# A change to a kernel

A Trainium2 kernel in Tile. Each change is traced through the code before it is run; then its result is given, and at the end why.

## The inputs

From the reference program:

~~~python
D_MODEL = 1024
BATCH = 1
SEQ = 512
DEPTH = 1
N_HEADS = 16
N_KV_HEADS = 2
GROUP = N_HEADS // N_KV_HEADS
HEAD_DIM = 64
WINDOW = 128
BLOCK = 128
ATTN_SCALE = 1.0 / math.sqrt(HEAD_DIM)
NEG_INF = -1e30
POOL_WINDOWS = (2, 4, 8, 16)
N_POOL_GROUPS = len(POOL_WINDOWS)
POOL_GROUP = 128
POOL_W = N_POOL_GROUPS * POOL_GROUP
Q_W = N_HEADS * HEAD_DIM
KV_W = N_KV_HEADS * HEAD_DIM
IN_W = Q_W + 2 * KV_W + POOL_W + 2 * D_MODEL
SPLITS = (Q_W, Q_W + KV_W, Q_W + 2 * KV_W, Q_W + 2 * KV_W + POOL_W, Q_W + 2 * KV_W + POOL_W + D_MODEL)
PEER_HEADS = 8
N_KEYS = 128
N_EXPERTS = N_KEYS * N_KEYS
D_KEY = 256
D_HALF = D_KEY // 2
PEER_TOPK = 16
PEER_CHUNK = 128
EPS = 1e-5
MIX_WIDTH = D_MODEL
RWKV_WIDTH = MIX_WIDTH // 2
RWKV_HEAD_DIM = 64
RWKV_HEADS = RWKV_WIDTH // RWKV_HEAD_DIM
RWKV_DECAY_LORA = 64
RWKV_AAA_LORA = 64
RWKV_GATE_LORA = 128
RWKV_GN_EPS = 64e-5
GLA_WIDTH = MIX_WIDTH - RWKV_WIDTH
GLA_HEADS = 4
GLA_DV = GLA_WIDTH // GLA_HEADS
GLA_DK = GLA_DV // 2
def setup_inputs(seed=0):
    out = dict(first_inputs(seed))
    for name, value in second_inputs(seed + 1).items():
        if name != "x":
            out[name + "_2"] = value
    return out
def setup_inputs(seed=0):
    import zlib
    import numpy as np
    out = dict(_drawn_inputs(seed))
    spreads = {}
    factors = {'attn_sinks': 7.405, 'rwkv_ln_b_2': 6.218, 'gla_a_up_2': 3.82, 'ple_gate_b_2': 8.0}
    for name, (base, spread) in spreads.items():
        noise = np.random.default_rng([zlib.crc32(name.encode()), seed]).standard_normal(out[name].shape)
        drawn = base * np.exp(spread * noise) if base else spread * noise
        out[name] = __import__('jax').numpy.asarray(drawn.astype(out[name].dtype))
    for name, factor in factors.items():
        out[name] = (out[name] * factor).astype(out[name].dtype)
    return out
~~~

## The kernel

This version passes the check below. Parts that the changes do not touch are left out, as marked.

~~~python
import math
from contextlib import ExitStack
import numpy as np
import concourse.bass as bass
import concourse.tile as tile
from concourse import mybir
F32 = mybir.dt.float32
F32R = mybir.dt.float32r
BF = mybir.dt.bfloat16
F16 = mybir.dt.float16
I32 = mybir.dt.int32
U32 = mybir.dt.uint32
AF = mybir.ActivationFunctionType
OP = mybir.AluOpType
AX = mybir.AxisListType
PSUM = bass.MemoryType.PSUM
DRAM = bass.MemoryType.DRAM
P = 128
T = 512
D = 1024
KD = D // P
NTMP = 5
WG = (4, 4, 5)
GAHEAD, PJ = 6, 2
KO = (4, 5, 6, 7, 0, 1, 2, 3)
NR = 1
GS = (2, 2, 1, 1)
SWC = lambda nc: nc.gpsimd.tensor_copy
ZP, OP_ = 2, 1
I16 = mybir.dt.int16
EB, QB, KB, ST = 2, 2, 2, 42
FA, GA1 = 1.0, 3
SCB = 3
SLK, GAB, VW, HB = -8, 8, 0.5, 6
G = 128
def unr(ap):
    return ap.bitcast(F32)
def drain(g):
    for _ in g:
        pass
class Kern:
    def __init__(self, ctx, tc, A, dbg=None):
        self.ctx, self.tc, self.nc, self.A, self.dbg = ctx, tc, tc.nc, A, dbg
        pool = lambda **kw: ctx.enter_context(tc.tile_pool(**kw))
        self.const = pool(name="const", bufs=1)
        self.wp = pool(name="wp", bufs=2)
        self.tmp = pool(name="tmp", bufs=2)
        self.res = pool(name="res", bufs=1)
        self.psum = pool(name="psum", bufs=4, space=PSUM)
        self.open_B()
        self.n = 0
        self.wx = None
    def open_B(self):
        self.Bst = ExitStack()
        self.B = self.Bst.enter_context(self.tc.tile_pool(name="B", bufs=1, side="right", reuse_waits="tile"))
        self.sq = self.B
    def open_A(self):
        self.Ast = ExitStack()
        self.Apool = self.Ast.enter_context(self.tc.tile_pool(name="A", bufs=1, side="right", reuse_waits="tile"))
    def dump(self, name, ap):
        if self.dbg and name in self.dbg:
            self.nc.sync.dma_start(self.dbg[name], ap)
    def mm(self):
        return self.psum.tile([P, 512], F32, name="mm", tag="mm", bufs=3)
    def aux(self):
        return self.psum.tile([P, 512], F32, name="aux", tag="aux", bufs=5)
    def split(self, src, hi, lo, eng=None):
        self.nc.scalar.copy(hi, src)
        (eng or self.nc.vector).tensor_tensor(lo, src, unr(hi), op=OP.subtract)
    def unit(self, src, kt, eng=None):
        nc = self.nc
        self.n += 1
        def buf(name, dt, base, extra):
            e = self.wx is not None and self.n % (base + extra) >= base
            p, n = (self.wx, extra) if e else (self.wp, base)
            return p.tile([P, 8, G], dt, name=name, tag=name, bufs=n)
        raw, hi, lo = buf("wraw", F32, 2, 2), buf("whi", F32R, 2, 1), buf("wlo", F32R, 2, 1)
        raw, hi, lo = raw[:, :kt], hi[:, :kt], lo[:, :kt]
        nc.sync.dma_start(raw, src)
        self.split(raw, hi, lo, eng)
        return hi, lo
    def mm3(self, ps, w, rhs, first=True, last=True, order=None):
        hi, lo = w
        kt = hi.shape[1]
        xh, xl = rhs
        n = 0
        for k in order or range(kt):
            wh, wl = hi[:, k], lo[:, k]
            for a, b in ((wh, xh(k)), (wh, xl(k)), (wl, xh(k))):
                n += 1
                self.nc.tensor.matmul(ps, a, b, start=first and n == 1, stop=last and n == 3 * kt)
    def dense(self, name, rhs, consume, groups=None, kt=KD):
        d = self.A[name]
        for g in (range(d.shape[0]) if groups is None else groups):
            ps = self.mm()
            self.mm3(ps, self.unit(d[g], kt), rhs)
            consume(g, ps)
    def rhs(self, hi, lo):
        return (lambda k: hi[:, k]), (lambda k: lo[:, k])
    def make_consts(self):
        nc, c = self.nc, self.const
        self.vec = c.tile([P, self.A["vecs"].shape[1]], F32, name="vec")
        nc.sync.dma_start(self.vec, self.A["vecs"])
        io = c.tile([P, P], I32, name="io")
        nc.gpsimd.iota(io, pattern=[[1, P]], base=0, channel_multiplier=-1)
        self.ident = c.tile([P, P], F32, name="ident")
        nc.vector.tensor_scalar(self.ident, io, 0.0, None, op0=OP.is_equal)
        self.ones = c.tile([P, P], F32, name="ones")
        nc.vector.memset(self.ones, 1.0)
        self.eps = {}
        for i, e in enumerate((1e-5, 1e-6, 64e-5)):
            t = c.tile([P, 1], F32, name=f"eps{i}")
            nc.vector.memset(t, e)
            self.eps[e] = t
    def v(self, name, k=None):
        o, n = VOFF[name]
        return self.vec[:, o:o + n] if k is None else self.vec[:, o + k:o + k + 1]
    def t(self):
        return self.tmp.tile([P, T], F32, name="t", tag="t", bufs=NTMP)
    def ssq(self, st, k, src, scale=None, sl=slice(0, T)):
        nc = self.nc
        n = "acc" if k == 0 else "sq" if k == KD - 1 else None
        if n and n not in st:
            st[n] = self.sq.tile([P, T], F32, name=n, tag=n, bufs=2)
        sq = (st[n] if n else self.t())[:, sl]
        if scale is None:
            nc.scalar.activation(sq, src, AF.Square)
        else:
            nc.scalar.activation(sq, src, AF.Square, scale=scale)
        if n is None:
            nc.vector.tensor_tensor(st["acc"][:, sl], st["acc"][:, sl], sq, op=OP.add)
    def ssum(self, st):
        ps = self.aux()
        self.nc.tensor.matmul(ps, self.ones, st["acc"], start=True, stop=False)
        self.nc.tensor.matmul(ps, self.ones, st["sq"], start=False, stop=True)
        return ps
    def rstd(self, st, eps, out):
        nc = self.nc
        ps = self.ssum(st)
        s = self.t()
        nc.scalar.activation(s, ps, AF.Sqrt, bias=self.eps[eps], scale=1.0 / D)
        nc.vector.reciprocal(out, s)
    def scols(self, st, th=slice(0, T)):
        n = (th.stop - th.start) // P
        ps = self.aux()[:, :2 * n].rearrange("p (b z) -> p b z", z=2)
        for b in range(n):
            tk = slice(th.start + b * P, th.start + b * P + P)
            self.nc.tensor.matmul(ps[:, b], st["acc"][:, tk], self.ones[:, :2], start=True, stop=False)
            self.nc.tensor.matmul(ps[:, b], st["sq"][:, tk], self.ones[:, :2], start=False, stop=True)
        return ps[:, :, 0]
    def rstd_cols(self, st, eps, th=slice(0, T)):
        return self.cols_rstd(self.scols(st, th), eps)
    def cols_rstd(self, ps, eps):
        nc = self.nc
        n = ps.shape[1]
        r = self.tmp.tile([P, 2, 4], F32, name="rcol", tag="rcol", bufs=4)
        nc.scalar.activation(r[:, 0, :n], ps, AF.Sqrt, bias=self.eps[eps], scale=1.0 / D)
        nc.vector.reciprocal(r[:, 1, :n], r[:, 0, :n])
        return r[:, 1, :n]
    def rstd_row(self, cols):
        n = cols.shape[1]
        ps = self.aux()
        for b in range(n):
            self.nc.tensor.transpose(ps[:, b * P:b * P + P], cols[:, b:b + 1].to_broadcast([P, P]), self.ident)
        return ps[:, :n * P]
    def block1(self):
        nc, tc = self.nc, self.tc
        st = ExitStack()
        p1 = self.c1 = st.enter_context(tc.tile_pool(name="b1", bufs=1))
        wk = st.enter_context(tc.tile_pool(name="b1w", bufs=2))
        xb = self.B.tile([P, 2, KD, T], F32R, name="xb", tag="B")
# ... lines 172 to 179 left out
        rs = p1.tile([P, T], F32, name="rs1")
        nc.scalar.copy(rs, self.rstd_row(self.rstd_cols(ss, 1e-5)))
        self.consts1()
        kv = p1.tile([P, 2, T], F32, name="kv")
        kz = p1.tile([P, 2, T], F32, name="kz")
        q = self.res.tile([P, KD, T], F32, name="q", tag="h")
        pz = p1.tile([P, 4, T], F32, name="pz")
        ya = self.Apool.tile([P, 2, KD, T], F32R, name="ya", tag="A")
        yah, yal = ya[:, 0], ya[:, 1]
        def zout(dst, m):
            f = AF.Identity if m < 14 else AF.Sigmoid
            def out(_, ps):
                t = self.t()
                nc.vector.tensor_tensor(t, ps, rs, op=OP.mult)
                nc.scalar.activation(dst, t, f, bias=self.v("b_in", m))
            return out
        X = self.rhs(xh, xl)
# ... lines 197 to 204 left out
        pf = p1.tile([P, 2, 4, T], F32R, name="pf", tag="t2")
        sgs, sga, t2 = {}, [], []
        def gate(m):
            sgs[m] = wk.tile([P, T], F32, name="sg", tag="sg", bufs=GA1 + 1)
            self.dense("w_in", X, zout(sgs[m], m + 22), [m + 22])
        def pool_up(m):
            if not t2:
                t2.append(p1.tile([P, KD, T], F32, name="t2", tag="t2"))
            self.dense("w_pool_up", self.rhs(*yp), lambda _, ps: nc.vector.tensor_tensor(
                t2[0][:, m], sgs.pop(m), ps, op=OP.mult), [m], 4)
        def gate_a(m):
            if not sga:
                sga.append(p1.tile([P, KD, T], F32, name="sga", tag="yp"))
            self.dense("w_in", X, zout(sga[0][:, m], m + 14), [m + 14])
# ... lines 219 to 234 left out
        def aout(m, ps):
            t = self.t()
            nc.vector.tensor_tensor(t, sga[:, m], ps, op=OP.mult)
            nc.gpsimd.tensor_tensor(t, t, t2[:, m], op=OP.add)
            self.split(t, mh[:, m], ml[:, m])
        self.dense("w_attn_up", self.rhs(yah, yal), aout)
        h = self.res.tile([P, KD, T], F32, name="h", tag="h")
        xg = self.Apool.tile([P, 2, KD, T], F32R, name="xg", tag="A")
        ss = {}
        def hout(m, ps):
            x = self.t()
            nc.sync.dma_start(x, self.A["xT"][:, m])
            nc.vector.tensor_tensor(h[:, m], x, ps, op=OP.add)
            f = self.t()
            nc.scalar.activation(f, h[:, m], AF.Copy, scale=self.v("ln_ffn_g", m))
            self.split(f, xg[:, 0, m], xg[:, 1, m])
            self.ssq(ss, m, h[:, m])
# ... lines 252 to 254 left out
    def attention(self, wk, kv, kz, q, yah, yal):
        nc = self.nc
        vt = wk.tile([P, 4, P], F32, name="vt", bufs=1)
        ps = self.aux().rearrange("p (b c) -> p b c", b=4)
# ... lines 259 to 263 left out
        S = {}
        def weights(b, hg):
            nk = P if b == 0 else 2 * P
            k0 = 0 if b == 0 else (b - 1) * P
            s = S[b, hg] = wk.tile([P, 2, 2, 2 * P], F32, name="sc", tag="sc", bufs=3)
# ... lines 269 to 273 left out
            for r in range(2):
                nc.vector.scalar_tensor_tensor(
                    s[:, r, :, :nk], pr[r][:, :, :nk], 0.125,
                    self.amask[:, None, 2 * P - nk:].to_broadcast([P, 2, nk]),
                    op0=OP.mult, op1=OP.add)
            mx = wk.tile([P, 2, 2], F32, name="mx", tag="mx")
            ng = wk.tile([P, 2, 2], F32, name="ng", tag="ng")
            sm = wk.tile([P, 2, 2], F32, name="sm", tag="sm")
            es = wk.tile([P, 2, 2], F32, name="es", tag="es")
            rc = wk.tile([P, 2, 2], F32, name="rc", tag="rc")
# ... lines 284 to 286 left out
            nc.vector.tensor_scalar(ng, mx, -1.0, None, op0=OP.mult)
            nc.vector.tensor_tensor(es, sk, mx, op=OP.subtract)
            for r in range(2):
                for i in range(2):
# ... lines 291 to 295 left out
            for r in range(2):
                nc.vector.tensor_tensor(s[:, r, :, :nk], s[:, r, :, :nk],
                                        rc[:, r, :, None].to_broadcast([P, 2, nk]), op=OP.mult)
        def apply(b, hg):
            nk = P if b == 0 else 2 * P
# ... lines 301 to 304 left out
            for r in range(2):
# ... lines 306 to 309 left out
                pT = wk.tile([P, 2, 2 * P], F32, name="pT", tag="pT", bufs=3)
# ... lines 311 to 324 left out
    def pooling(self, p1, pz, th, tl, yp):
        nc = self.nc
        sp = p1.tile([P, 4, T], F32, name="sp", tag="yp")
# ... lines 328 to 335 left out
        def mix():
            hi, lo = self.unit(self.A["w_pool_grp"], 4)
            for j in range(4):
                f, s, x = self.t(), sp[:, j], pz[:, j]
                n = 2 << j
                nc.vector.scalar_tensor_tensor(f, s, 1.0 / n, x, op0=OP.mult, op1=OP.subtract)
                nc.vector.tensor_tensor(f[:, :n], s[:, :n], self.icnt[:, :n], op=OP.mult)
                nc.vector.tensor_tensor(f[:, :n], f[:, :n], x[:, :n], op=OP.subtract)
                self.split(f, th[:, j], tl[:, j])
            y = p1.tile([P, 2, 4, T], F32R, name="yp", tag="yp")
# ... lines 346 to 354 left out
    def consts1(self):
        nc, c = self.nc, self.c1
        self.sink = c.tile([P, 2, 8], F32, name="sink")
# ... lines 358 to 360 left out
        rel = self.t()[:, :2 * P]
        nc.gpsimd.iota(rel, pattern=[[-1, 2 * P]], base=P, channel_multiplier=1,
                       allow_small_or_imprecise_dtypes=True)
        self.amask = c.tile([P, 2 * P], F32, name="amask")
# ... lines 365 to 368 left out
        self.icnt = c.tile([P, 16], F32, name="icnt")
        t = c.tile([P, 16], F32, name="cnt")
        nc.gpsimd.iota(t, pattern=[[1, 16]], base=1, channel_multiplier=0, allow_small_or_imprecise_dtypes=True)
        nc.vector.reciprocal(self.icnt, t)
    def peer(self, h, xg, ss):
        nc, tc = self.nc, self.tc
        A = self.A
        NB = 3
        ND, T0 = NB * P, P
        TG, NT = 16, NB * P // 16
        GA = GAHEAD
        st = ExitStack()
        px = st.enter_context(tc.tile_pool(name="px", bufs=1))
        dr = st.enter_context(tc.tile_pool(name="dr", bufs=1, space=DRAM))
        Gd = dr.tile([16, P, NT, 8, TG], F32, name="Gd")
        gad = [dr.tile([P, 8, ND], F32, name=f"gad{n}") for n in range(GA - 1)]
        xtd = px.tile([P, KD, P], F32, name="xtd")
        gid = px.tile([P, P], I32, name="gid")
        gat = px.tile([P, P], F32, name="gat")
        pga = st.enter_context(tc.tile_pool(name="pga", bufs=1, reuse_waits="tile"))
        def ga_tile():
            return pga.tile([P, ND], F32, name="ga", tag="ga", bufs=GAB)
        e = ExitStack()
        pe = e.enter_context(tc.tile_pool(name="pe", bufs=1))
        rt1 = e.enter_context(tc.tile_pool(name="rt1", bufs=2))
        rt0 = e.enter_context(tc.tile_pool(name="rt0", bufs=1))
        skT = pe.tile([P, 16, P], F32, name="skT")
# ... lines 396 to 399 left out
        cst = pe.tile([P, 2, 15, P], F16, name="cst")
        for r_ in range(1, 16):
            nc.gpsimd.memset(cst[:, 0, r_ - 1], float(starts[r_]))
        nc.gpsimd.iota(cst[:, 1], pattern=[[1, 15], [0, P]], base=1, channel_multiplier=0,
                       allow_small_or_imprecise_dtypes=True)
        idn = {}
        for n in (-1, 16, 8, 5, 4, 3, 2, 1):
            idn[n] = pe.tile([P, P], F16, name=f"idn{n}")
            nc.vector.tensor_scalar(idn[n], self.ident, float(-n), None, op0=OP.mult)
        id1 = idn[-1]
        iox = pe.tile([P, P, 8], F16, name="iox")
        nc.gpsimd.iota(iox, pattern=[[1, P], [0, 8]], base=0, channel_multiplier=0,
                       allow_small_or_imprecise_dtypes=True)
        rc = self.rstd_cols(ss, 1e-5)
        row = self.rstd_row(rc)
        xb = self.B.tile([P, 2, KD, T], F32R, name="xb2", tag="B")
        xh, xl = xb[:, 0], xb[:, 1]
        for c in range(2):
            ps = self.aux().rearrange("p (k d) -> p k d", k=4)
            for k in range(4 * c, 4 * c + 4):
                f = self.t()
                nc.vector.scalar_tensor_tensor(f, h[:, k], self.v("ln_ffn_g", k), row, op0=OP.mult, op1=OP.mult)
                self.split(f, xh[:, k], xl[:, k], nc.gpsimd)
                nc.tensor.transpose(ps[:, k % 4], f[:, :P], self.ident)
            nc.scalar.copy(xtd[:, 4 * c:4 * c + 4], ps)
        sv = [(rt0 if b == 0 else pe).tile([P, 8, 2, 16], F32, name=f"sv{b}") for b in range(4)]
        siu = [(rt0 if b == 0 else pe).tile([P, 8, 2, 16], U32, name=f"siu{b}") for b in range(4)]
        sc0 = rt0.tile([P, 16, P], F32, name="sc0")
        def top16(rt, v, i, s, n):
            s2 = rt.tile([P, P], F32, name="s2", tag="s2", bufs=4)[:, :n]
            nc.vector.max(v[:, 0:8], s)
            nc.vector.max_index(i[:, 0:8], v[:, 0:8], s)
            nc.vector.match_replace(s2, v[:, 0:8], s, -3e38)
            nc.vector.max(v[:, 8:16], s2)
            nc.vector.max_index(i[:, 8:16], v[:, 8:16], s2)
        def stage1(b, m, s):
            top16(rt0 if b == 0 else rt1, sv[b][:, m // 2, m % 2], siu[b][:, m // 2, m % 2], s, P)
        def qout(m, ps):
            qt = self.t()
            nc.scalar.copy(qt, ps)
            p2 = self.aux().rearrange("p (b k) -> p b k", b=4)
            for b in range(4):
                nc.tensor.matmul(p2[:, b], qt[:, b * P:(b + 1) * P], skT[:, m], start=True, stop=True)
            sc = rt1.tile([P, 3, P], F32, name="sc", tag="sc", bufs=SCB)
            for b in range(4):
                nc.scalar.activation(sc0[:, m] if b == 0 else sc[:, b - 1], p2[:, b], AF.Copy, scale=rc[:, b:b + 1])
            for b in range(1, 4):
                stage1(b, m, sc[:, b - 1])
# ... lines 448 to 450 left out
        gp_ = g_st.enter_context(tc.tile_pool(name="gst", bufs=2, side="right", reuse_waits="tile"))
        def route(b):
            s, rt = sv[b], rt0 if b == 0 else rt1
            cd = rt.tile([P, 8, 50], F32, name="cd", tag="cd", bufs=1)
            for a, n in enumerate(lens[:8]):
                nc.vector.tensor_tensor(cd[:, :, starts[a]:starts[a] + n], s[:, :, 1, :n],
                                        s[:, :, 0, a:a + 1].to_broadcast([P, 8, n]), op=OP.add)
            nc.vector.tensor_tensor(cd[:, :, 42:], s[:, :, 0, 8:], s[:, :, 1, 0:1].to_broadcast([P, 8, 8]), op=OP.add)
            fv = rt.tile([P, 8, 16], F32, name="fv", tag="fv")
            fi = rt.tile([P, 8, 16], U32, name="fi", tag="fi")
            for hh in range(8):
                top16(rt, fv[:, hh], fi[:, hh], cd[:, hh], 50)
            f16 = rt.tile([P, P], F16, name="f16", tag="f16")
            nc.vector.tensor_copy(f16.rearrange("p (k h) -> p k h", h=8), fi.rearrange("p h k -> p k h"))
            sf = rt.tile([P, 2, 16, 8], F16, name="sf", tag="sf", bufs=1)
            df = rt.tile([P, 2, 15, 8], F16, name="df", tag="df", bufs=1)
            nc.vector.tensor_copy(sf, siu[b].rearrange("p h z r -> p z r h"))
            nc.vector.tensor_tensor(df, sf[:, :, 1:], sf[:, :, :15], op=OP.subtract)
            ge = rt1.tile([P, 16, P], F16, name="ge", tag="ge", bufs=2)
            nc.vector.tensor_tensor(ge[:, 1:], cst[:, 0], f16[:, None].to_broadcast([P, 15, P]), op=OP.is_le)
            pb = self.aux()[:, :P]
            nc.tensor.matmul(pb, id1, f16, start=True, stop=False)
            for r_ in range(1, 16):
                nc.tensor.matmul(pb, idn[lens[r_ - 1]], ge[:, r_], start=False, stop=r_ == 15)
            b16 = rt.tile([P, P], F16, name="b16", tag="b16")
            nc.scalar.copy(b16, pb)
            gb = rt1.tile([P, 16, P], F16, name="gb", tag="ge", bufs=2)
            nc.vector.tensor_tensor(gb[:, 1:], cst[:, 1], b16[:, None].to_broadcast([P, 15, P]), op=OP.is_le)
            terms = []
            for z, x in ((0, ge), (1, gb)):
                x4 = x.rearrange("p r (k h) -> p r k h", h=8)
                nc.vector.tensor_copy(x4[:, 0], sf[:, z, 0, None].to_broadcast([P, 16, 8]))
                nc.vector.tensor_tensor(x4[:, 1:], x4[:, 1:], df[:, z, :, None].to_broadcast([P, 15, 16, 8]), op=OP.mult)
                terms.append([x[:, r_] for r_ in range(16)])
            g = gat if b == 0 else rt.tile([P, P], F32, name="gg", tag="gg")
            g3 = g.rearrange("p (k h) -> p h k", h=8)
            sm = rt.tile([P, 8], F32, name="sm8", tag="sm8")
            nc.vector.tensor_tensor(g3, fv, fv[:, :, 0:1].to_broadcast([P, 8, 16]), op=OP.subtract)
            nc.scalar.activation(g3, g3, AF.Exp)
            nc.vector.tensor_reduce(sm, g3, axis=AX.X, op=OP.add)
            nc.vector.reciprocal(sm, sm)
            nc.vector.tensor_tensor(g3, g3, sm[:, :, None].to_broadcast([P, 8, 16]), op=OP.mult)
            return terms, g
        def table(b, terms, g, between):
            rt = rt1
            ps = self.aux().rearrange("p (c t) -> p c t", c=4)
            for z in range(2):
# ... lines 498 to 500 left out
            ijT = rt.tile([P, 2, P], F16, name="ijT", tag="ijT")
            gs = rt.tile([P, 2, P], F32, name="gs", tag="gs", bufs=1)
            gp = rt.tile([P, 2, P], F16, name="gp", tag="gp")
            nc.scalar.copy(ijT, ps[:, 0:2])
            nc.scalar.activation(gs[:, 0], ps[:, 2], AF.Copy, scale=float(2 ** 14))
            nc.vector.tensor_copy(gp[:, 0], gs[:, 0])
            nc.vector.tensor_copy(gs[:, 1], gp[:, 0])
            nc.vector.tensor_tensor(gp[:, 1], gs[:, 0], gs[:, 1], op=OP.subtract)
            for u in range(P // TG):
                stg = gp_.tile([P, P, TG], F32, name="stg", tag="stg", bufs=2)
                for t8 in range(0, TG, 8):
                    tk = slice(u * TG + t8, u * TG + t8 + 8)
                    oi = gp_.tile([P, P, 8], F16, name="oi", tag="oi")
                    oj = gp_.tile([P, P, 8], F16, name="oj", tag="oj")
                    j1 = gp_.tile([P, 2, P, 8], F16, name="j1", tag="j1")
                    nc.vector.tensor_tensor(oi, iox, ijT[:, 0, None, tk].to_broadcast([P, P, 8]), op=OP.is_equal)
                    nc.vector.tensor_tensor(oj, iox, ijT[:, 1, None, tk].to_broadcast([P, P, 8]), op=OP.is_equal)
                    nc.vector.tensor_tensor(j1[:, 0], oj, gp[:, 0, None, tk].to_broadcast([P, P, 8]), op=OP.mult)
                    (nc.gpsimd if (u * 2 + t8 // 8) % PJ == 0 else nc.vector).tensor_tensor(j1[:, 1], oj, gp[:, 1, None, tk].to_broadcast([P, P, 8]), op=OP.mult)
                    for t4 in range(0, 8, 4):
                        ps = self.aux().rearrange("p (t i) -> p t i", t=4)
                        for t in range(4):
                            for z in range(2):
                                nc.tensor.matmul(ps[:, t], j1[:, z, :, t4 + t], oi[:, :, t4 + t],
                                                 start=z == 0, stop=z == 1)
                        nc.scalar.activation(stg[:, :, t8 + t4:t8 + t4 + 4].rearrange("p i t -> p t i"), ps, AF.Copy,
                                             scale=2.0 ** -14)
                    between()
# ... lines 529 to 531 left out
        X = ((lambda k: xh[:, k, T0:]), (lambda k: xl[:, k, T0:]))
        def u_tile(n, out):
            ps = self.mm()[:, :ND]
            self.mm3(ps, self.unit(A["uT"][n], KD, nc.gpsimd), X)
            nc.scalar.activation(out, ps, AF.Gelu)
        def ahead(n):
            ga, n = ga_tile(), (n + 8) % (GA * 8)
            u_tile(n, ga)
            if n < 8:
                kept.append(ga)
            else:
                nc.sync.dma_start(gad[n // 8 - 1][:, n % 8], ga)
        kept = []
        def first(b):
# ... lines 546 to 554 left out
            fj = rt0.tile([P, P], F32, name="fj")
# ... lines 556 to 560 left out
        def between():
            nonlocal steps, units
            steps += 1
            if steps in (8, 24):
                routed[steps // 16 + 2] = route(steps // 16 + 2)
            if steps > 32 and steps % 2:
                next(rest, None)
            while units < steps * (GA * 8 - HB) / 48:
                ahead(units)
                units += 1
# ... lines 571 to 579 left out
        pl = l.enter_context(tc.tile_pool(name="pl", bufs=2, reuse_waits="tile"))
        pg = l.enter_context(tc.tile_pool(name="pg", bufs=2, reuse_waits="tile"))
        pw = l.enter_context(tc.tile_pool(name="pw", bufs=2, side="right", reuse_waits="tile"))
        self.wx = l.enter_context(tc.tile_pool(name="wx", bufs=1, reuse_waits="tile"))
        yg = pg.tile([P, D], F32, name="yg", bufs=1)
        ag = pg.tile([P, P], F32, name="ag", bufs=1)
# ... lines 586 to 592 left out
        def dep(i, after):
            tc.add_manual_dep(i.ins, after.ins.name, mybir.DependencyInfo(
                mybir.DependencyClass.Sync, mybir.DependencyReason.DATA), reason="pace")
        def gather(after):
            z, n = gq.pop(0)
            r = pg.tile([P, D], F32, name="gr", tag="gr", bufs=6)
            dep(nc.gpsimd.indirect_dma_start(out=r, out_offset=None, in_=(A["u"], A["v"])[z],
                                             in_offset=bass.IndirectOffsetOnAxis(ap=gid[:, n:n + 1], axis=0)), after)
            held.append((z, n, r))
        def use(after):
# ... lines 603 to 608 left out
            if z == 0:
                jk = pg.tile([P, D], BF, name="jk", tag="jk", bufs=1)
# ... lines 611 to 620 left out
        def pace(w, ins):
            nonlocal done, step
            step += w
            while done < total * step / steps and gq:
                if len(held) > 3:
                    use(ins)
                gather(ins)
                done += 1
        for gi in range(16):
            gt = pl.tile([P, NT, 8, TG], F32, name="gt", tag="gt", bufs=2)
            W = []
            nc.sync.dma_start(gt, Gd[gi])
            for i in range(8):
# ... lines 634 to 641 left out
                wh = pw.tile([P, ND], F32R, name="wh", tag="wh", bufs=8)
                wl = pw.tile([P, ND], F32R, name="wl", tag="wl", bufs=8)
# ... lines 644 to 649 left out
            Y = ((lambda k: W[k][0]), (lambda k: W[k][1]))
# ... lines 651 to 672 left out
    def consts2(self):
        nc, c = self.nc, self.c2
        dif = self.t()[:, :P]
        nc.gpsimd.iota(dif, pattern=[[1, P]], base=0, channel_multiplier=-1, allow_small_or_imprecise_dtypes=True)
        self.bones = c.tile([P, P], F32, name="bones")
        self.bonesx = c.tile([P, P], F32, name="bonesx")
        self.bsel = c.tile([P, 2], F32, name="bsel")
# ... lines 680 to 684 left out
        m = self.smask = c.tile([P, 2, 2, P], BF, name="smask")
        for d, z, op in ((0, 0, OP.is_gt), (0, 1, OP.is_ge), (1, 0, OP.is_lt), (1, 1, OP.is_le)):
            nc.vector.tensor_scalar(m[:, d, z], dif, 0.0, None, op0=op)
        pi, ti, xr = (self.t().bitcast(I32)[:, :P] for _ in range(3))
        nc.gpsimd.iota(pi, pattern=[[0, P]], base=0, channel_multiplier=1)
        nc.gpsimd.iota(ti, pattern=[[1, P]], base=0, channel_multiplier=0)
        nc.vector.tensor_tensor(xr, pi, ti, op=OP.bitwise_xor)
        xf = self.t()[:, :P]
        nc.vector.tensor_copy(xf, xr)
        self.lev = c.tile([P, 7, P], BF, name="lev")
        self.part(xf, self.lev, range(8))
        self.lev0 = c.tile([P, 2, P], BF, name="lev0")
# ... lines 697 to 703 left out
    def part(self, x, out, lv):
        nc = self.nc
        for i in range(len(lv) - 1):
            t = self.t()[:, :P]
            nc.vector.tensor_scalar(t, x, float(2 ** lv[i]), None, op0=OP.is_ge)
            nc.vector.scalar_tensor_tensor(out[:, i], x, float(2 ** lv[i + 1]), t, op0=OP.is_lt, op1=OP.mult)
    def start2(self):
        nc = self.nc
        x2 = self.B.tile([P, 2, KD, T], F32R, name="x2", tag="B")
        gg = self.tmp.tile([P, KD], F32, name="gg2", tag="gg2", bufs=1)
        nc.vector.tensor_tensor(gg, self.v("ln_final_g"), self.v("norm_mix_pre"), op=OP.mult)
        s1, s2 = {}, {}
        def take(h, k):
            self.scale_split(h[:, k], gg[:, k:k + 1], x2[:, 0, k], x2[:, 1, k])
            self.ssq(s1, k, h[:, k])
            self.ssq(s2, k, h[:, k], scale=self.v("ln_final_g", k))
        self.s2 = (x2, s1, s2)
        return take
    def scale_split(self, src, scale, hi, lo):
        self.nc.scalar.activation(hi, src, AF.Copy, scale=scale)
        self.nc.vector.scalar_tensor_tensor(lo, src, scale, unr(hi), op0=OP.mult, op1=OP.subtract)
    def block2(self, h, out):
        nc, tc = self.nc, self.tc
        A = self.A
        x2, s1, s2 = self.s2
        st = ExitStack()
        dr = st.enter_context(tc.tile_pool(name="dr2", bufs=1, space=DRAM))
        hd = dr.tile([P, KD, T], F32, name="hd")
        mx = ExitStack()
        m1 = mx.enter_context(tc.tile_pool(name="m1", bufs=1, reuse_waits="tile"))
        self.c2 = m1
        gx = ExitStack()
        wk = gx.enter_context(tc.tile_pool(name="glap", bufs=1, reuse_waits="tile"))
        rr = wk.tile([P, T], F32, name="rr")
        rkv = m1.tile([P, 12, T], F32, name="rkv")
        r1 = rkv[:, 11]
        c1 = self.rstd_cols(s1, 1e-5)
        ps = self.scols(s2)
        cc = wk.tile([P, 2, 4], F32, name="cc")
# ... lines 743 to 751 left out
        X = self.rhs(x2[:, 0], x2[:, 1])
        wlo, glo, alo = (m1.tile([P, T], F32, name=n) for n in ("wlo", "glo", "alo"))
        lw = m1.tile([P, 3, 512], F32, name="lora")
        nc.sync.dma_start(lw, A["lora"])
        def prep_tiles(pool):
            return tuple(pool.tile([P] + x, F32, name="rw_" + n) for n, x in
                         (("kk", [T]), ("b", [T]), ("F", [2, 4, P + 1]), ("D", [2, 4, P + 1])))
        self.prep_tiles = [prep_tiles(m1)]
        def padded(ps):
            z = wk.tile([P, T + 2], F32, name="zp", tag="zp", bufs=2)
            nc.gpsimd.memset(z[:, 0:1], 0.0)
            nc.gpsimd.memset(z[:, T + 1:], 0.0)
            nc.vector.tensor_tensor(z[:, 1:T + 1], ps, rr, op=OP.mult)
            return z
        def shift(m, ps, out):
            z = padded(ps)
            s = self.t()
            nc.gpsimd.tensor_tensor(s, z[:, :T], z[:, 2:], op=OP.add)
            nc.vector.scalar_tensor_tensor(s, s, 0.5, z[:, 1:T + 1], op0=OP.mult, op1=OP.subtract)
            nc.vector.scalar_tensor_tensor(out, s, self.v("rwkv_mu", m), z[:, 1:T + 1], op0=OP.mult, op1=OP.add)
        def conv(m, ps, out):
            z = padded(ps)
            t = self.t()
            nc.scalar.activation(t, z[:, 1:T + 1], AF.Copy, scale=self.v("gla_conv", 8 + m))
            nc.vector.scalar_tensor_tensor(t, z[:, :T], self.v("gla_conv", m), t, op0=OP.mult, op1=OP.add)
            nc.vector.scalar_tensor_tensor(out, z[:, 2:], self.v("gla_conv", 16 + m), t, op0=OP.mult, op1=OP.add)
# ... lines 778 to 781 left out
        F = next(gates)
        W2 = lambda n, b=1: wk.tile([P, 2, T], F32, name=n, tag=n, bufs=b)
        H = [{} for _ in range(4)]
# ... lines 785 to 807 left out
        def rkvin(j):
            self.dense("w_in_2", X, lambda _, ps: shift(3 + j, ps, rkv[:, j]), [3 + j])
# ... lines 810 to 814 left out
        def hout():
            for j in range(KD):
                nc.vector.scalar_tensor_tensor(h[:, j], h[:, j], self.v("ln_final_g", j), r1, op0=OP.mult, op1=OP.mult)
                nc.sync.dma_start(hd[:, j], h[:, j])
                yield 1
# ... lines 820 to 828 left out
        for hd_ in range(4):
# ... lines 830 to 833 left out
            for _ in self.gla(wk, hd_, z["q"], z["k"], z["v"], z["g"], F, levi, y):
# ... lines 835 to 837 left out
                if hd_ == 0 and next(hout, None) is None and not y:
                    y.append(self.res.tile([P, KD, T], F32, name="ymix", tag="h"))
# ... lines 840 to 854 left out
        self.wk2 = ex.enter_context(tc.tile_pool(name="rwo", bufs=1, reuse_waits="tile"))
        with tc.tile_pool(name="rwp", bufs=1, side="right", reuse_waits="tile") as wk:
            self.ar = wk.tile([P, 2, 2, 2, P], F32, name="rc_AR")
# ... lines 858 to 861 left out
        fy = self.fy = st.enter_context(tc.tile_pool(name="fy", bufs=1, side="right", reuse_waits="tile"))
        yx = fy.tile([P, 2, KD, T], F32R, name="fp1", tag="fp1")
        self.wx = ex.enter_context(tc.tile_pool(name="wx2", bufs=1, side="right", reuse_waits="tile"))
# ... lines 865 to 873 left out
        for m, ps in enumerate(p0):
# ... lines 875 to 880 left out
    def bsum(self, src, ones=None):
        ps = self.aux()
        self.nc.tensor.matmul(ps, self.bones if ones is None else ones, src, start=True, stop=True)
        return ps
    def head_rstd(self, sq, lowest=None, eps=None, scale=1.0):
        nc = self.nc
        ps = self.aux()[:, :8].rearrange("p (b z) -> p b z", z=2)
        for b in range(4):
            nc.tensor.matmul(ps[:, b], sq[:, b * P:b * P + P], self.bsel, start=True, stop=True)
        r = self.tmp.tile([P, 2, 4, 2], F32, name="hcol", tag="hcol", bufs=2)
# ... lines 891 to 895 left out
        nc.vector.reciprocal(r[:, 1], r[:, 0])
        nc.scalar.copy(sq.rearrange("p (b z c) -> p b z c", b=4, z=2), r[:, 1, :, :, None].to_broadcast([P, 4, 2, 64]))
        ps = self.aux()
        for b in range(4):
            nc.tensor.transpose(ps[:, b * P:b * P + P], sq[:, b * P:b * P + P], self.ident)
        return ps
    def rwkv(self, wk, sets, lw, wlo, glo, alo):
        W, GAP = WG[:2]
# ... lines 904 to 925 left out
    def rwkv_prep(self, wk, w, lw, wlo, alo, glo=None):
# ... lines 927 to 930 left out
        ps = self.aux()
        nc.tensor.matmul(ps, lw[:64, 1, cs], alo[:64], start=True, stop=True)
        nc.scalar.activation(b, ps, AF.Sigmoid, bias=self.v("rwkv_a0", hp))
# ... lines 934 to 956 left out
        CD = math.exp(-0.5)
        fac = self.tmp.tile([P, 2, 3], F32, name="rw_fac", tag="rw_fac", bufs=3)
# ... lines 959 to 966 left out
    def rwkv_out(self, w, lw, glo):
# ... lines 968 to 970 left out
        S = {}
        for step in range(4):
            for d in range(2):
# ... lines 974 to 984 left out
                s1 = wk.tile([P, 64], F32, name="rw_S", tag=f"rw_S{d}", bufs=2)
# ... lines 986 to 998 left out
        ps = self.bsum(y)
# ... lines 1000 to 1006 left out
        ps = self.head_rstd(sq, eps=64e-5, scale=1.0 / 64)
# ... lines 1008 to 1010 left out
        ps = self.aux()
        nc.tensor.matmul(ps, lw[:, 2, cs], glo, start=True, stop=True)
        nc.vector.tensor_tensor(y, y, ps, op=OP.mult)
    def rwkv_chunk(self, wk, c, w):
        nc = self.nc
        r, kk, b, k2, v, Ea, Eb, y = (w[n] for n in ("r", "kk", "b", "k", "v", "Ea", "Eb", "y"))
        tk = slice(c * P, c * P + P)
        C4 = lambda n, b=WG[0]: wk.tile([P, 4, P], F32, name=n, tag=n, bufs=b)
# ... lines 1019 to 1021 left out
        Aa = wk.tile([P, 2, P], F32, name="rc_A", tag="rc_A", bufs=1)
        Ar = wk.tile([P, 2, P], F32, name="rc_Ar", tag="rc_Ar", bufs=WG[0])
        BK = wk.tile([P, 2, 2, P], F32, name="rc_BK", tag="rc_BK", bufs=1)
        AR = self.ar
# ... lines 1026 to 1037 left out
        S = wk.tile([P, 2, P], F32, name="rc_S", tag="rc_S", bufs=WG[0])
        sb = wk.tile([P, 2, 2, P], F32, name="rc_sb", tag="rc_sb", bufs=WG[0])
        sk = wk.tile([P, 2, 2, 2, P], F32, name="rc_sk", tag="rc_sk", bufs=1)
# ... lines 1041 to 1054 left out
        vt = wk.tile([P, P], F32, name="rc_vt", tag="rc_vt", bufs=WG[0])
        bk = C4("rc_bk")
        bt, kt = (bk[:, 0], bk[:, 1]), (bk[:, 2], bk[:, 3])
        R = wk.tile([P, 2, 2, P], F32, name="rc_R", tag="rc_R", bufs=WG[0])
        R4 = R.rearrange("p h d (x c) -> p (h d x) c", x=2)
        ps = v4(self.aux())
# ... lines 1061 to 1066 left out
        ps = v4(self.aux())
# ... lines 1068 to 1071 left out
        ps = v4(self.aux())
# ... lines 1073 to 1078 left out
        py = self.aux()[:, :P]
# ... lines 1080 to 1083 left out
        A = wk.tile([P, 2, P], F32, name="rc_At", tag="rc_At", bufs=WG[0])
        Ap = wk.tile([P, 2, P], F32, name="rc_Ap", tag="rc_Ap", bufs=WG[0])
        BB = wk.tile([P, 2, 2, P], F32, name="rc_B", tag="rc_B", bufs=WG[0])
        Sl = wk.tile([P, 2, P], F32, name="rc_SL", tag="rc_SL", bufs=WG[0])
# ... lines 1088 to 1092 left out
        for l in range(1, 7):
# ... lines 1094 to 1110 left out
            Z = Ap
# ... lines 1112 to 1120 left out
        TT = (A, BB[:, 0])
# ... lines 1122 to 1138 left out
        PH = self.wk2.tile([P, 2, 64], F32, name="rc_PH", tag="rc_PH", bufs=WG[2])
        PS = self.wk2.tile([P, 2, 64], F32, name="rc_PS", tag="rc_PS", bufs=WG[2])
        RH = self.wk2.tile([P, 2, P], F32, name="rc_RH", tag="rc_RH", bufs=WG[2])
# ... lines 1142 to 1148 left out
    def gla_gates(self, wk, lw, alo):
        nc = self.nc
        F = wk.tile([P, 4, T + 1], F32, name="gl_F")
        nc.gpsimd.memset(F[:, :, 0:1], 0.0)
        yield F
        x = wk.tile([P, 5 * T], F32, name="gl_x", tag="gl_sc", bufs=1)
# ... lines 1155 to 1169 left out
    def gla(self, wk, hd, qd, kd, v, g, gates, levi, yo):
        nc = self.nc
        W = lambda n, b=1: wk.tile([P, T], F32, name=n, tag=n, bufs=b)
        F = gates[:, hd]
# ... lines 1174 to 1176 left out
        vt = wk.tile([P, 4, P], F32, name="gl_vt", tag="gl_vt", bufs=2)
        ps = self.aux().rearrange("p (b t) -> p b t", b=4)
# ... lines 1179 to 1182 left out
        sf = wk.tile([P, 5 * T], F32, name="gl_sc", tag="gl_sc", bufs=1)
        sc = sf[:, :4 * T].rearrange("p (b t) -> p b t", b=4)
        acc = sf.rearrange("p (b x) -> p b x", b=4)[:, :, :P]
        ps = self.aux().rearrange("p (b t) -> p b t", b=4)
# ... lines 1187 to 1190 left out
        for l in range(9):
            s = 1 << l
            nb = T // (2 * s)
            E = W("gl_E", EB)
            vb = lambda x: x.rearrange("p (n s) -> p n s", n=nb)
            L, R = slice(0, s), slice(s, 2 * s)
# ... lines 1197 to 1200 left out
            Q, K = W("gl_Q", QB), W("gl_K", KB)
# ... lines 1202 to 1229 left out
        ps = self.aux()[:, :8].rearrange("p (b z) -> p b z", z=2)
        for b in range(4):
            nc.tensor.matmul(ps[:, b], sq[:, b * P:b * P + P], self.ones[:, :2], start=True, stop=True)
        r = self.tmp.tile([P, 2, 4], F32, name="rcol", tag="rcol", bufs=4)
        nc.scalar.activation(r[:, 0], ps[:, :, 0], AF.Sqrt, bias=self.eps[1e-6], scale=1.0 / P)
        def norm():
            nc.vector.reciprocal(r[:, 1], r[:, 0])
            yield 1
            nc.vector.scalar_tensor_tensor(o, o, self.v("gla_norm", 0), self.rstd_row(r[:, 1]),
                                           op0=OP.mult, op1=OP.mult)
            nc.vector.tensor_tensor(yo[0][:, 4 + hd], o, g, op=OP.mult)
# ... lines 1241 to 1244 left out
    def post(self, h, name, y, row, th, then, add=None):
        nc = self.nc
        for k in range(KD):
            t = self.f1.tile([P, T // 2], F32, name="pt", tag="pt", bufs=4)
            nc.vector.scalar_tensor_tensor(t, y[:, k, th], self.v(name, k), row, op0=OP.mult, op1=OP.mult)
            (add[k % 2] if add else nc.gpsimd).tensor_tensor(h[:, k, th], h[:, k, th], t, op=OP.add)
            then(k)
    def post_row(self, st, th):
        return self.rstd_row(self.rstd_cols(st, 1e-6, th))
    def tail(self, hd, yx, p0, out):
        nc, tc, A = self.nc, self.tc, self.A
        st = ExitStack()
        f1 = self.f1 = st.enter_context(tc.tile_pool(name="f1", bufs=1, side="right", reuse_waits="tile"))
        self.sq = f1
        half = [slice(0, T // 2), slice(T // 2, T)]
        part = lambda i, n=8: (self.fy if i == 1 else f1).tile([P, 2, n, T], F32R, name=f"fp{i}", tag=f"fp{i}")
        x = f1.tile([P, 2, KD, T], F32R, name="fx", tag="fx")
        ev = f1.tile([P, 4, T], F32, name="ev")
        y = f1.tile([P, KD, T], F32, name="y1", tag="fp2")
        h = self.res.tile([P, KD, T], F32, name="h2", tag="h")
        for k in range(KD):
            nc.sync.dma_start(h[:, k], hd[:, k])
        R = lambda x, sl=slice(0, T): ((lambda k: x[:, 0, k, sl]), (lambda k: x[:, 1, k, sl]))
        def keep(y, st, m, ps, sl):
            nc.scalar.copy(y[:, m, sl], ps[:, sl])
            self.ssq(st, m, ps[:, sl], sl=sl)
        def load_p(name, tag, pool=f1):
            ph = pool.tile([P, 2, 2, T], F32R, name=name, tag=tag)
            for k in range(2):
                t = self.t()
                nc.sync.dma_start(t, A["pT"][:, k])
                self.split(t, ph[:, 0, k], ph[:, 1, k])
            return ph
        def experts(ms, dst, ph):
            for m in ms:
                ps = self.mm()
                raw, hi, lo = (f1.tile([P, 2, G], d, name=n, tag=n, bufs=2)
                               for n, d in (("er", F32), ("eh", F32R), ("el", F32R)))
                nc.sync.dma_start(raw, A["ple_proj"][m])
                self.split(raw, hi, lo)
                self.mm3(ps, (hi, lo), R(ph))
                nc.scalar.copy(dst[:, m % 4], ps)
        def norm_split(pre, sums, th):
            last = []
            def f(k):
                self.scale_split(h[:, k, th], self.v(pre, k), x[:, 0, k, th], x[:, 1, k, th])
                sq = f1.tile([P, T // 2], F32, name="ps", tag="ps", bufs=4)
                nc.scalar.activation(sq, h[:, k, th], AF.Square)
                if k % 2 == 0:
                    last.append(sq)
                    return
                nc.gpsimd.tensor_tensor(sq, sq, last.pop(), op=OP.add)
                for b in range(2):
                    nc.tensor.matmul(sums[:, b], sq[:, b * P:b * P + P], self.ones[:, :2],
                                     start=k == 1 and b == 0, stop=k == KD - 1 and b == 1)
# ... lines 1300 to 1308 left out
        rr = f1.tile([P, T], F32, name="rr2")
# ... lines 1310 to 1319 left out
        for th, row, sm in zip(half, rows, sums):
# ... lines 1321 to 1325 left out
        NF = 22
        fs = [None] * 3
        def ffn(m, pg, pu, th):
            i = m // 8
            if fs[i] is None:
                fs[i] = part(i, 8 if i < 2 else 6)
            t, u = self.t()[:, th], self.t()[:, th]
            nc.vector.tensor_tensor(t, pg[:, th], rr[:, th], op=OP.mult)
            nc.scalar.activation(t, t, AF.Silu)
            nc.vector.tensor_tensor(u, pu[:, th], rr[:, th], op=OP.mult)
            nc.gpsimd.tensor_tensor(t, t, u, op=OP.mult)
            self.split(t, fs[i][:, 0, m % 8, th], fs[i][:, 1, m % 8, th])
# ... lines 1338 to 1346 left out
        y = f1.tile([P, KD, T], F32, name="y2", tag="fx")
# ... lines 1348 to 1361 left out
        ey = f1.tile([P, 12, T], F32, name="ey", tag="fp2")
        ev2 = ey[:, 8:]
        experts(range(4, 8), ev2, load_p("p2", "fp1", self.fy))
        for th, row in zip(half, rows):
# ... lines 1366 to 1369 left out
        def ple(m, ps, th):
            t = self.t()[:, th]
            nc.scalar.activation(t, ps[:, th], AF.Sigmoid, bias=self.v("ple_gate_b", m))
            nc.vector.tensor_tensor(y[:, m, th], t, (ev, ev2)[m // 4][:, m % 4, th], op=OP.mult)
            self.ssq(s, m, y[:, m, th], sl=th)
# ... lines 1375 to 1383 left out
        for th, row in zip(half, rows):
# ... lines 1385 to 1387 left out
VOFF = {}
QPERM = np.concatenate([np.r_[m * 64:m * 64 + 64, (8 + m) * 64:(8 + m) * 64 + 64] for m in range(8)])
def cols(v):
    return np.ascontiguousarray(v.reshape(-1, P).T)
def wtile(w, g=G):
    k, m = w.shape
    return np.ascontiguousarray(w.reshape(k // P, P, m // g, g).transpose(2, 1, 0, 3))
def layout(inputs):
    i = {k: np.asarray(v) for k, v in inputs.items()}
    A = {}
    vecs = []
    off = 0
    def vec(name, v):
        nonlocal off
        c = cols(v)
        VOFF[name] = (off, c.shape[1])
        off += c.shape[1]
        vecs.append(c)
# ... lines 1406 to 1461 left out
def program(tc, A, out):
    with ExitStack() as ctx:
        k = Kern(ctx, tc, A)
        k.open_A()
        h, xg, ss = k.block1()
        k.peer(h, xg, ss)
        k.block2(h, out)
def kernel(**inputs):
# ... lines 1470 to 1475 left out
    for name, a in layout(inputs).items():
        arrays[f"in_{name}_dram"] = a
        A[name] = nc.dram_tensor(f"in_{name}_dram", a.shape, _mybir.dt.from_np(a.dtype), kind="ExternalInput").ap()
    out = nc.dram_tensor("out_0_dram", (P, KD, T), F32, kind="ExternalOutput").ap()
# ... lines 1480 to 1485 left out
~~~

## The check

Each version is built for the chip and then run in the instruction-level simulator with its race detector on. The run must end, and the outputs must be finite and agree with the reference within bounds. A version can fail by a data race, a semaphore race, a deadlock, NaN or inf, wrong values, a read of memory that it has not written, or a refusal by the build. The simulator fills memory that was never written with NaN and refuses most reads of bytes that still belong to an earlier tile. Tile gives a tile its slot at its first write; tiles of one tag take their slots in the order in which the code first writes them, while other ready work may be reordered; a deadlock over slots is found when the kernel is built. The race detector takes semaphore waits and drains, with what follows from them, as order. Queue order serves between TensorE's matmuls and transposes, except in the row-tile case below; on another engine it does not order a compute instruction's write after an earlier compute instruction's read, whatever the distance. It also counts as data races, when nothing orders them, two engines on one PSUM bank and 32-partition quadrant, reads included; two matmuls from different row tiles of one tiling mode into one bank and quadrant; and two Pool instructions in which different Q7 cores both read or both write the same 16 partitions, the cores being counted from each operand's start partition. A wait on an engine's compute instruction covers its earlier compute instructions. Most reads of SBUF or PSUM bytes last written under another tensor's name are refused, padding included.

## Change 1, to the kernel above

~~~diff
--- before.py
+++ after.py
@@ -397,19 +397,21 @@
         starts, lens = [0], (16, 8, 5, 4, 3, 2, 2, 2, 1, 1, 1, 1, 1, 1, 1, 1)
         for n in lens[:-1]:
             starts.append(starts[-1] + n)
-        cst = pe.tile([P, 2, 15, P], F16, name="cst")
+        pairs = lambda x: x.rearrange("p t (e z) -> p t e z", z=2)
+        cst = pe.tile([P, 2, 15, 2], F16, name="cst")
         for r_ in range(1, 16):
             nc.gpsimd.memset(cst[:, 0, r_ - 1], float(starts[r_]))
-        nc.gpsimd.iota(cst[:, 1], pattern=[[1, 15], [0, P]], base=1, channel_multiplier=0,
+        nc.gpsimd.iota(cst[:, 1], pattern=[[1, 15], [0, 2]], base=1, channel_multiplier=0,
                        allow_small_or_imprecise_dtypes=True)
         idn = {}
         for n in (-1, 16, 8, 5, 4, 3, 2, 1):
             idn[n] = pe.tile([P, P], F16, name=f"idn{n}")
             nc.vector.tensor_scalar(idn[n], self.ident, float(-n), None, op0=OP.mult)
         id1 = idn[-1]
-        iox = pe.tile([P, P, 8], F16, name="iox")
-        nc.gpsimd.iota(iox, pattern=[[1, P], [0, 8]], base=0, channel_multiplier=0,
+        iox = pe.tile([P, P], F16, name="iox")
+        nc.gpsimd.iota(iox, pattern=[[1, P]], base=0, channel_multiplier=0,
                        allow_small_or_imprecise_dtypes=True)
+        iox8 = pairs(iox[:, None].to_broadcast([P, 8, P]))
         rc = self.rstd_cols(ss, 1e-5)
         row = self.rstd_row(rc)
         xb = self.B.tile([P, 2, KD, T], F32R, name="xb2", tag="B")
@@ -467,7 +469,8 @@
             nc.vector.tensor_copy(sf, siu[b].rearrange("p h z r -> p z r h"))
             nc.vector.tensor_tensor(df, sf[:, :, 1:], sf[:, :, :15], op=OP.subtract)
             ge = rt1.tile([P, 16, P], F16, name="ge", tag="ge", bufs=2)
-            nc.vector.tensor_tensor(ge[:, 1:], cst[:, 0], f16[:, None].to_broadcast([P, 15, P]), op=OP.is_le)
+            row15 = lambda i: cst[:, i, :, None].to_broadcast([P, 15, P // 2, 2])
+            nc.vector.tensor_tensor(pairs(ge[:, 1:]), row15(0), pairs(f16[:, None].to_broadcast([P, 15, P])), op=OP.is_le)
             pb = self.aux()[:, :P]
             nc.tensor.matmul(pb, id1, f16, start=True, stop=False)
             for r_ in range(1, 16):
@@ -475,7 +478,7 @@
             b16 = rt.tile([P, P], F16, name="b16", tag="b16")
             nc.scalar.copy(b16, pb)
             gb = rt1.tile([P, 16, P], F16, name="gb", tag="ge", bufs=2)
-            nc.vector.tensor_tensor(gb[:, 1:], cst[:, 1], b16[:, None].to_broadcast([P, 15, P]), op=OP.is_le)
+            nc.vector.tensor_tensor(pairs(gb[:, 1:]), row15(1), pairs(b16[:, None].to_broadcast([P, 15, P])), op=OP.is_le)
             terms = []
             for z, x in ((0, ge), (1, gb)):
                 x4 = x.rearrange("p r (k h) -> p r k h", h=8)
@@ -498,30 +501,34 @@
                 for n, x in enumerate(terms[z]):
                     nc.tensor.matmul(ps[:, z], x, id1, start=n == 0, stop=n == 15)
             nc.tensor.transpose(ps[:, 2], g, self.ident)
-            ijT = rt.tile([P, 2, P], F16, name="ijT", tag="ijT")
+            ijT = rt.tile([P, 2, P, 2], F16, name="ijT", tag="ijT")
             gs = rt.tile([P, 2, P], F32, name="gs", tag="gs", bufs=1)
-            gp = rt.tile([P, 2, P], F16, name="gp", tag="gp")
-            nc.scalar.copy(ijT, ps[:, 0:2])
+            gp = rt.tile([P, 2, P, 2], F16, name="gp", tag="gp")
+            twice = lambda x: x[:, :, None].to_broadcast([P, P, 2])
+            for z in range(2):
+                nc.scalar.copy(ijT[:, z], twice(ps[:, z]))
             nc.scalar.activation(gs[:, 0], ps[:, 2], AF.Copy, scale=float(2 ** 14))
-            nc.vector.tensor_copy(gp[:, 0], gs[:, 0])
-            nc.vector.tensor_copy(gs[:, 1], gp[:, 0])
-            nc.vector.tensor_tensor(gp[:, 1], gs[:, 0], gs[:, 1], op=OP.subtract)
+            nc.vector.tensor_copy(gp[:, 0], twice(gs[:, 0]))
+            nc.vector.tensor_copy(gs[:, 1], gp[:, 0, :, 0])
+            nc.vector.tensor_tensor(gp[:, 1], twice(gs[:, 0]), twice(gs[:, 1]), op=OP.subtract)
             for u in range(P // TG):
                 stg = gp_.tile([P, P, TG], F32, name="stg", tag="stg", bufs=2)
                 for t8 in range(0, TG, 8):
                     tk = slice(u * TG + t8, u * TG + t8 + 8)
-                    oi = gp_.tile([P, P, 8], F16, name="oi", tag="oi")
-                    oj = gp_.tile([P, P, 8], F16, name="oj", tag="oj")
-                    j1 = gp_.tile([P, 2, P, 8], F16, name="j1", tag="j1")
-                    nc.vector.tensor_tensor(oi, iox, ijT[:, 0, None, tk].to_broadcast([P, P, 8]), op=OP.is_equal)
-                    nc.vector.tensor_tensor(oj, iox, ijT[:, 1, None, tk].to_broadcast([P, P, 8]), op=OP.is_equal)
-                    nc.vector.tensor_tensor(j1[:, 0], oj, gp[:, 0, None, tk].to_broadcast([P, P, 8]), op=OP.mult)
-                    (nc.gpsimd if (u * 2 + t8 // 8) % PJ == 0 else nc.vector).tensor_tensor(j1[:, 1], oj, gp[:, 1, None, tk].to_broadcast([P, P, 8]), op=OP.mult)
+                    oi = gp_.tile([P, 8, P], F16, name="oi", tag="oi")
+                    oj = gp_.tile([P, 8, P], F16, name="oj", tag="oj")
+                    j1 = gp_.tile([P, 2, 8, P], F16, name="j1", tag="j1")
+                    row = lambda x: x[:, tk, None].to_broadcast([P, 8, P // 2, 2])
+                    nc.vector.tensor_tensor(pairs(oi), iox8, row(ijT[:, 0]), op=OP.is_equal)
+                    nc.vector.tensor_tensor(pairs(oj), iox8, row(ijT[:, 1]), op=OP.is_equal)
+                    nc.vector.tensor_tensor(pairs(j1[:, 0]), pairs(oj), row(gp[:, 0]), op=OP.mult)
+                    (nc.gpsimd if (u * 2 + t8 // 8) % PJ == 0 else nc.vector).tensor_tensor(
+                        pairs(j1[:, 1]), pairs(oj), row(gp[:, 1]), op=OP.mult)
                     for t4 in range(0, 8, 4):
                         ps = self.aux().rearrange("p (t i) -> p t i", t=4)
                         for t in range(4):
                             for z in range(2):
-                                nc.tensor.matmul(ps[:, t], j1[:, z, :, t4 + t], oi[:, :, t4 + t],
+                                nc.tensor.matmul(ps[:, t], j1[:, z, t4 + t], oi[:, t4 + t],
                                                  start=z == 0, stop=z == 1)
                         nc.scalar.activation(stg[:, :, t8 + t4:t8 + t4 + 4].rearrange("p i t -> p t i"), ps, AF.Copy,
                                              scale=2.0 ** -14)
~~~

### Trace

1. Hunks in order.
 - Constants: `cst` goes from `[P, 2, 15, P]` to `[P, 2, 15, 2]`, and `iox` from `[P, P, 8]` to `[P, P]`. New helpers are `pairs` and the view `iox8`. The memset and iota shapes shrink. Pool `pe`.
 - `route`: both `is_le` instructions take 4-D views of `ge`, `gb`, `cst`, `f16`, `b16`. Tag `ge` keeps its size.
 - `table`, head: `ijT` and `gp` become `[P, 2, P, 2]`. One ScalarE copy becomes two, and three VectorE instructions change views. It reads aux bank `ps`.
 - `table`, inner: `oi`, `oj` become `[P, 8, P]` and `j1` becomes `[P, 2, 8, P]`. Four elementwise instructions use `pairs`/`row`, and matmul operands become `j1[:, z, t4 + t]` and `oi[:, t4 + t]`. No semaphores are hand-written.

2. Writes of `cst`. `cst[:, 0, r_ - 1]` is now `[P, 2]`. For r_=1 it fills row 0 with starts[1]=16, for r_=8 row 7 with starts[8]=42, and for r_=15 row 14 with starts[15]=49. Rows 0..14 are complete. The iota on `cst[:, 1]`, `[P, 15, 2]`, has pattern `[[1, 15], [0, 2]]`, 30 elements against 30, giving value 1+row in both columns. All 60 elements per partition are written before use.

3. Does `row15` select what the old operand held? `cst[:, i, :, None]` consumes the plane, keeps 15, inserts 1 and leaves the last 2: `[P, 15, 1, 2]`. The broadcast to `[P, 15, 64, 2]` has steps 2, 0, 1. Both elements of each pair are equal, so element (r, e, z) is the threshold for r+1, as before. `pairs(ge[:, 1:])` is `[P, 15, 64, 2]` with steps 128, 2, 1. `pairs` of the broadcast `f16` has steps 0, 2, 1. Position 2e+z matches on output and input. At r=0, e=63, z=1 the output is `ge[:, 1, 127]`, compared with `f16[127]` and 16. The result is identical.

4. Are three free dimensions legal for `tensor_tensor`? The kernel already issues `x4[:, 1:]`, `[P, 15, 16, 8]`, with `df[:, z, :, None]` broadcast at steps 8, 0, 1, which cannot merge. The new ones have the same rank. Inputs are all fp16 in SBUF starting at partition 0, so no different-quadrant pair arises.

5. `iox`: the iota writes 0..127 along the row, exact in fp16. `iox[:, None].to_broadcast([P, 8, P])` gives steps 0, 1; splitting the last dimension gives `[P, 8, 64, 2]` with steps 0, 2, 1. Only a step-1 dimension is split, so the zero step never has to be merged. `iox8[p, t, e, z]` is 2e+z.

6. PSUM side of `table`. `ps` is `[P, 4, 128]` in one aux bank. The matmuls fill `ps[:, 0]` and `ps[:, 1]`, and the transpose fills `ps[:, 2]`. The two copies read `twice(ps[:, z])`, `[P, 128, 2]` with steps 1, 0, and write `ijT[:, z]`, `[P, 128, 2]`, dense. Over z=0 and 1, all 512 elements of `ijT` are written. A ScalarE read from PSUM is legal, and fp16 goes to SBUF, so the PSUM narrow-write rule is not involved. Could the extra copy race with TensorE on the bank? Both copies and the following activation are traced accessors of the same tile, and its release depends on all of them; Tile supplies the waits, and every reader of this `ps` is on ScalarE after the TensorE writers.

7. `gp`. `gs[:, 0]` is `[P, 128]` F32, scaled by 2^14. `gp[:, 0]` gets each value twice. `gs[:, 1]` reads `gp[:, 0, :, 0]`, `[P, 128]` at step 2, one copy of each rounded value. `gp[:, 1]` is the difference of `twice(gs[:, 0])` and `twice(gs[:, 1])`, `[P, 128, 2]` throughout. The high and low planes carry the same numbers as before, with no unwritten element. The same-engine read-after-write chains are as before, and Tile tracks them: the Trainium skill warns that VectorE's drain alone does not make such a read safe, and here the semaphores are generated by Tile from the traced accesses.

8. Inner loop views. `row(ijT[:, 0])`: x is `[P, 128, 2]`, and `x[:, tk, None]` is `[P, 8, 1, 2]`, broadcast to `[P, 8, 64, 2]` with steps 2, 0, 1. First trip u=0, t8=0: tk=0..7, elements 0..15. Middle trip u=3, t8=8: tk=56..63. Last trip u=7, t8=8: tk=120..127, elements 240..255 of 256, in bounds. `oi[p, t, c]` is (c == i of token tk.start+t) on partition p. The lambda closes over `tk`, but it is called in the same trip, so late binding changes nothing.

9. Matmul orientation. Formerly `j1[:, z, :, t4 + t]` was `[P, 128]` at step 8; now `j1[:, z, t4 + t]` is `[P, 128]` dense, with the same token and the same expert key. `oi[:, t4 + t]` likewise. For t4=4, t=3 the token is index 7 of 8. Start and stop flags are untouched: z=0 starts and z=1 adds to the same 128 columns before the next t starts, so a later start does not disturb an unfinished group. The `stg` evacuation still places ps[t] at `t8 + t4 + t`.

10. Pool instruction. With PJ=2, `(u * 2 + t8 // 8) % 2` is 0 at t8=0, so Pool writes `pairs(j1[:, 1])`, `[P, 8, 64, 2]`, from `oj` and `gp[:, 1]`, all SBUF. VectorE writes `j1[:, 0]`, a disjoint 2048-byte half. Every operand starts at partition 0, so each core keeps its own 16 partitions and no cross-core overlap appears. The TensorE reads depend on both writers through the tile.

11. Slots and bytes. `oi`, `oj`: 8*128*2 = 2048 bytes, as before; `j1` 4096, as before. `ijT` and `gp` grow 512 to 1024 bytes, two buffers each: +2048 in total. `cst` falls 7680 to 120 and `iox` 2048 to 256, about 9.3 KB less before padding. The left side shrinks by roughly 7 KB, so no space refusal comes from this. No tag's buffer count or first-write order changes, hence no new slot cycle.

12. Names. `row` in `table` becomes local and shadows the peer-level PSUM `row`. Would an earlier use in `table` break? The printed lines of `table` use no `row`, and the diff's context shows that part of the left-out loop holds matmuls over `terms[z]`. `row` in `peer` is consumed in the `xb2` loop, outside `table`. `pairs` is defined before `route` and `table`. Lines of `first`, and some of `table`, are left out; whether they touch `iox` or `cst` cannot be seen, and nothing is assumed.

13. Weighing. No fault was found. Values are the same arithmetic on duplicated pairs, bounds hold on the last trip, and space falls. The riskiest new access is `row(ijT[:, 0])` against `iox8`; it is closed by the two copies into `ijT[:, z]`, which fill both pair elements, and by equal `[P, 8, 64, 2]` shapes. The remaining doubt is the builder's handling of `rearrange` on a broadcast view and the unseen lines. The forecast is that the version passes.

Verdict before the run: it passes the check (chance of passing: 92 in 100).

### Result

The version passed the check. It also gave the right result on a Trainium2 chip.

## Why change 1 passed

A near version was refused by the build:

~~~text
ValueError: Not enough space for pool "rt0" with 16.5625 kb per partition, max_allocated=0 in MemoryType.SB. There was 16.3125 kb per partition left
  Pool allocated at kernel.py:394
  line 1487, in kernel: program(tc, A, out)
  line 1469, in program: with ExitStack() as ctx:
~~~

From that version to this one:

~~~diff
--- before.py
+++ after.py
@@ -398,8 +398,9 @@
         for n in lens[:-1]:
             starts.append(starts[-1] + n)
-        cst = pe.tile([P, 2, 15, P], F16, name="cst")
+        pairs = lambda x: x.rearrange("p t (e z) -> p t e z", z=2)
+        cst = pe.tile([P, 2, 15, 2], F16, name="cst")
         for r_ in range(1, 16):
             nc.gpsimd.memset(cst[:, 0, r_ - 1], float(starts[r_]))
-        nc.gpsimd.iota(cst[:, 1], pattern=[[1, 15], [0, P]], base=1, channel_multiplier=0,
+        nc.gpsimd.iota(cst[:, 1], pattern=[[1, 15], [0, 2]], base=1, channel_multiplier=0,
                        allow_small_or_imprecise_dtypes=True)
         idn = {}
@@ -411,5 +412,4 @@
         nc.gpsimd.iota(iox, pattern=[[1, P]], base=0, channel_multiplier=0,
                        allow_small_or_imprecise_dtypes=True)
-        pairs = lambda x: x.rearrange("p t (e z) -> p t e z", z=2)
         iox8 = pairs(iox[:, None].to_broadcast([P, 8, P]))
         rc = self.rstd_cols(ss, 1e-5)
@@ -470,5 +470,6 @@
             nc.vector.tensor_tensor(df, sf[:, :, 1:], sf[:, :, :15], op=OP.subtract)
             ge = rt1.tile([P, 16, P], F16, name="ge", tag="ge", bufs=2)
-            nc.vector.tensor_tensor(ge[:, 1:], cst[:, 0], f16[:, None].to_broadcast([P, 15, P]), op=OP.is_le)
+            row15 = lambda i: cst[:, i, :, None].to_broadcast([P, 15, P // 2, 2])
+            nc.vector.tensor_tensor(pairs(ge[:, 1:]), row15(0), pairs(f16[:, None].to_broadcast([P, 15, P])), op=OP.is_le)
             pb = self.aux()[:, :P]
             nc.tensor.matmul(pb, id1, f16, start=True, stop=False)
@@ -478,5 +479,5 @@
             nc.scalar.copy(b16, pb)
             gb = rt1.tile([P, 16, P], F16, name="gb", tag="ge", bufs=2)
-            nc.vector.tensor_tensor(gb[:, 1:], cst[:, 1], b16[:, None].to_broadcast([P, 15, P]), op=OP.is_le)
+            nc.vector.tensor_tensor(pairs(gb[:, 1:]), row15(1), pairs(b16[:, None].to_broadcast([P, 15, P])), op=OP.is_le)
             terms = []
             for z, x in ((0, ge), (1, gb)):
~~~

The tightest place is space in the left SBUF pools, not the arithmetic.

The change doubles `ijT` and `gp`. Each goes from 2·128·2 = 512 to 1024 bytes, and `rt = rt1` has two buffers, so together they add 2048 bytes. Shrinking `iox` from 2048 to 256 bytes returns only 1792. The net is +256 bytes, 0.25 kb.

The near version made those two edits but kept `cst = pe.tile([P, 2, 15, P], F16, name="cst")`, 7680 bytes. The message says `rt0` needs 16.5625 kb and 16.3125 kb is left, a shortfall of exactly 0.25 kb. By this count the earlier passing kernel had no slack there.

`cst = pe.tile([P, 2, 15, 2], F16, name="cst")` takes 120 bytes, 7560 fewer before padding, so `rt0` fits. The rule, that the pools must fit in one partition, comes from the message.

The smaller table stays correct through `row15`. It broadcasts each threshold pair to `[P, 15, P // 2, 2]`, matching `pairs(ge[:, 1:])` and `pairs(gb[:, 1:])`. The memsets and the iota fill both columns of all 15 rows.

The trace in hindsight. The forecast was right. Step 11 decided it: recounted, 7560 + 1792 − 2048 = 7304 bytes saved, its "roughly 7 KB". Its growth of 2048 bytes against the 1792 from `iox` gives the near version's 256-byte shortfall. Steps 3, 6 and 8 close the values: shapes `[P, 15, 64, 2]` and `[P, 8, 64, 2]`, last trip elements 240 to 255 of 256, and 512 `ijT` elements written.



The result settles the doubt in step 13 about `rearrange` on a broadcast view, and the rank question in step 4. Step 12 left the unseen lines of `first` and `table` open; the pass shows that nothing there conflicts with the new shapes.

To carry over. When a layout change duplicates elements in double-buffered tiles of a nearly full SBUF, add growth times buffers against each shrunk constant in bytes. Then check that a constant shrunk to pay for it is broadcast back to the same element order.
